# A change to a kernel

A Trainium2 kernel in Tile. Each change is traced through the code before it is run; then its result is given, and at the end why.

## The inputs

From the reference program:

~~~python
D_MODEL = 1024
BATCH = 1
SEQ = 1024
DEPTH = 1
N_META = 16
CHUNK = 64
META_PAD = (-N_META) % CHUNK
GLA_H = 4
GLA_DK = D_MODEL // 2 // GLA_H
GLA_DV = D_MODEL // GLA_H
GLA_LR = 16
GLA_TAU = 16.0
ML_H = 4
ML_DK = D_MODEL // 2 // ML_H
ML_DV = D_MODEL // ML_H
ML_CONV = 4
ML_F_BIAS = 3.0
D_FF = ((8 * D_MODEL // 3) + 127) // 128 * 128
FFN_CONV = 3
EPS = 1e-6
GLA_QK = GLA_H * GLA_DK
GLA_V = GLA_H * GLA_DV
ML_QK = ML_H * ML_DK
ML_V = ML_H * ML_DV
IN_SIZES = (GLA_QK, GLA_QK, GLA_V, GLA_V, GLA_LR,
            ML_QK, ML_QK, ML_V, ML_V, ML_H, ML_H,
            D_MODEL, D_MODEL)
N_IN = sum(IN_SIZES)
kernel_name = 'hybrid_gla_mlstm_convffn_meta'
_drawn_inputs = setup_inputs
def setup_inputs(seed: int = 0) -> dict:
    key = jax.random.key(seed)
    ks = jax.random.split(key, 24)
    nrm = lambda k, shape, s: jax.random.normal(k, shape, jnp.float32) * s
    f_off = sum(IN_SIZES[:10])
    b_in = nrm(ks[4], (DEPTH, N_IN), 0.02)
    b_in = b_in.at[:, f_off:f_off + ML_H].add(ML_F_BIAS)
    return {
        'x': jax.random.normal(ks[0], (BATCH, SEQ, D_MODEL), jnp.float32),
        'meta': nrm(ks[1], (N_META, D_MODEL), 1.0),
        'norm_mix': 1.0 + nrm(ks[2], (DEPTH, D_MODEL), 0.02),
        'w_in': nrm(ks[3], (DEPTH, D_MODEL, N_IN), D_MODEL ** -0.5),
        'b_in': b_in,
        'gla_w_gate': nrm(ks[5], (DEPTH, GLA_LR, GLA_QK), GLA_LR ** -0.5),
        'gla_b_gate': nrm(ks[6], (DEPTH, GLA_QK), 0.02),
        'gla_norm': 1.0 + nrm(ks[7], (DEPTH, GLA_DV), 0.02),
        'ml_conv_w': nrm(ks[8], (DEPTH, ML_CONV, 2 * ML_QK), ML_CONV ** -0.5),
        'ml_conv_b': nrm(ks[9], (DEPTH, 2 * ML_QK), 0.02),
        'ml_norm': 1.0 + nrm(ks[10], (DEPTH, ML_V), 0.02),
        'w_branch_gla': nrm(ks[11], (DEPTH, GLA_V, D_MODEL), GLA_V ** -0.5),
        'w_branch_ml': nrm(ks[12], (DEPTH, ML_V, D_MODEL), ML_V ** -0.5),
        'w_out': nrm(ks[13], (DEPTH, D_MODEL, D_MODEL), D_MODEL ** -0.5),
        'norm_ffn': 1.0 + nrm(ks[14], (DEPTH, D_MODEL), 0.02),
        'ffn_w_up': nrm(ks[15], (DEPTH, D_MODEL, 2 * D_FF), D_MODEL ** -0.5),
        'ffn_conv_w': nrm(ks[16], (DEPTH, FFN_CONV, 2 * D_FF), FFN_CONV ** -0.5),
        'ffn_conv_b': nrm(ks[17], (DEPTH, 2 * D_FF), 0.02),
        'ffn_w_down': nrm(ks[18], (DEPTH, D_FF, D_MODEL), D_FF ** -0.5),
        'norm_final': 1.0 + nrm(ks[19], (D_MODEL,), 0.02),
    }
def setup_inputs(seed=0):
    import zlib
    import numpy as np
    out = dict(_drawn_inputs(seed))
    spreads = {}
    factors = {'norm_mix': 3.16,
     'gla_b_gate': 8.0,
     'gla_norm': 8.0,
     'ml_conv_b': 64.0,
     'ml_norm': 64.0,
     'norm_ffn': 11.501,
     'ffn_conv_b': 11.531,
     'norm_final': 8.065}
    for name, (base, spread) in spreads.items():
        noise = np.random.default_rng([zlib.crc32(name.encode()), seed]).standard_normal(out[name].shape)
        drawn = base * np.exp(spread * noise) if base else spread * noise
        out[name] = __import__('jax').numpy.asarray(drawn.astype(out[name].dtype))
    for name, factor in factors.items():
        out[name] = (out[name] * factor).astype(out[name].dtype)
    return out
~~~

## The kernel

This version passes the check below. Parts that the changes do not touch are left out, as marked.

~~~python
from contextlib import ExitStack, nullcontext
from itertools import islice
import concourse.bass as bass
import concourse.tile as tile
from concourse import mybir
from concourse._compat import with_exitstack
from concourse.masks import make_identity
F32 = mybir.dt.float32
F32R = mybir.dt.float32r
U8 = mybir.dt.uint8
AF = mybir.ActivationFunctionType
OP = mybir.AluOpType
PSUM = bass.MemoryType.PSUM
DRAM = bass.MemoryType.DRAM
P = 128
D = 1024
NM = 16
SEQ = 1024
T = NM + SEQ
NK = D // P
NP = SEQ + 2
# ... lines 22 to 26 left out
NJ = FF // P
# ... lines 28 to 37 left out
def hybrid_kernel(ctx, tc, x, meta, norm_mix, w_in, b_in, gla_w_gate, gla_b_gate, gla_norm,
# ... lines 39 to 52 left out
    wp = wctx.enter_context(tc.tile_pool(name="wp", bufs=3))
# ... lines 54 to 107 left out
    def prep(src, shape, name):
        if name == "gk1":
            raw = hd.tile([P, T], F32, name="wr_" + name, tag="raw", bufs=1)[:, :NK * P].rearrange(
                "p (k n) -> p k n", n=P)
        else:
            raw = wp.tile(shape, F32, name="wr_" + name, tag="wr", bufs=2)
        nc.sync.dma_start(raw, src)
        wH = wp.tile(shape, F32R, name="wH_" + name, tag="wH")
        wL = wp.tile(shape, F32R, name="wL_" + name, tag="wL")
        with tc.issue_after(held[0]) if held else nullcontext():
            copied[:] = [nc.scalar.activation(wH, raw, AF.Copy).ins]
            parted[:] = [nc.vector.tensor_tensor(wL, raw, wH.bitcast(F32), OP.subtract).ins]
        return wH, wL
# ... lines 121 to 123 left out
    def prep_small():
        raw = wp.tile([P, T], F32, name="wr_lr", tag="gst", bufs=1)[:, :NK * 24].rearrange("p (k n) -> p k n", k=NK)
        at = 0
        for p0, off, n in SMALL:
            nc.sync.dma_start(raw[:, :, at:at + n], w_in[:, off:off + n].rearrange("(k p) n -> p k n", p=P))
            h = lr2[:, :, p0:p0 + n]
            nc.scalar.activation(h, raw[:, :, at:at + n], AF.Copy)
            nc.vector.tensor_tensor(lr2[:, :, 64 + p0:64 + p0 + n], raw[:, :, at:at + n], h.bitcast(F32), OP.subtract)
            at += n
    def small_proj():
        U.get(uk["lr"])
# ... lines 135 to 137 left out
        for t0, n in TH_ALL:
            pt = ps.tile([P, 512], F32, name=f"plr{t0}", tag="pj", bufs=3)
            for k in range(NK):
                first, both = (xL, 64), (xH, P)
                for j, (x, m) in enumerate((both, first) if k < NK - 1 else (first, both)):
# ... lines 143 to 153 left out
    def pack():
        lrs, K = decay_in[0], NM + 1
        nc.gpsimd.memset(wgp.bitcast(F32), 0.0)
        src = lrs[64:64 + K, :3 * P]
        for p0 in (0, 32):
            nc.scalar.activation(wgp[p0:p0 + K], src, AF.Copy)
        nc.vector.tensor_tensor(wgp[64:64 + K], src, wgp[0:K].bitcast(F32), OP.subtract)
# ... lines 161 to 165 left out
    class Units:
# ... lines 167 to 171 left out
        def get(self, u, ahead=2):
            while self.done <= min(u + ahead, len(self.specs) - 1):
                with hp(PRI_W if self.done > 2 else 1):
                    spec = self.specs[self.done]
                    self.got[self.done] = prep(*spec) if spec else prep_small()
                self.done += 1
            return self.got[u]
    PRI_W, PRI_E, PRI_Q, PRI_D, PRI_N = 2500, 2500, 600, 600, 400
    U = Units()
    def proj_cm(u, thirds, base, evac, bank=None):
        wH, wL = U.get(u, 1 if u > 2 else 0)
        for at, (t0, n) in enumerate(thirds):
            if u > 2 and at == 1:
                U.get(u, 2)
            pt = bank(t0) if bank else ps.tile([P, 512], F32, name=f"pj{u}_{t0}", tag="pj", bufs=3)
            pairs = ((wH, xH), (wH, xL), (wL, xH))
            steps = [(k, pair) for k in range(NK) for pair in pairs]
            if u < 3 and t0 == 0:
                steps = [(k, pair) for pair in pairs for k in range(NK)]
            for i, (k, (a, b)) in enumerate(steps):
# ... lines 192 to 207 left out
    def proj_v(us, bB, vt, vm):
        U.get(us[0])
        U.get(us[1], 1)
        S = []
        for j in range(2):
            pt = ps.tile([P, 512], F32, name=f"pv{us[j]}_t", tag="pj", bufs=3)
            i = 0
            for k in range(NK):
                wH, wL = (w[:, k % 4, P * j:P * (j + 1)] for w in U.got[us[k // 4]])
                for a, b in ((wH, xH), (wL, xH), (wH, xL)):
# ... lines 218 to 242 left out
        for c in range(2, NC):
# ... lines 244 to 246 left out
            for k in range(NK):
                wH, wL = U.got[us[k // 4]]
                for a, b in ((xH, wH), (xH, wL), (xL, wH)):
# ... lines 250 to 259 left out
    def u_cm(w, n0, name):
        return U.add(wsrc(w, 0, NK, n0, P), [P, NK, P], name)
    def u_v(n0, name):
        return [U.add(wsrc(w_in, 4 * g, 4, n0, DV), [P, 4, DV], f"{name}{g}") for g in range(2)]
    uk, uq, uv, ugb = {}, {}, {}, {}
    TAIL, COVER, END = (0, 1, 2), (3, 4), (7,)
    def head_units(s):
# ... lines 267 to 270 left out
        if s == 0:
            uk[1] = u_cm(w_in, O_GK + P, "gk1")
            uk["lr"] = U.add()
# ... lines 274 to 286 left out
        small.append((dst, bass.AP(tensor=ap.tensor, offset=ap.offset + off, ap=[[P, n], [1, P]])))
# ... lines 288 to 368 left out
    def turn_x(i):
        c0 = NM + P * (i - 1)
        for g in range(2):
# ... lines 372 to 375 left out
            with hp(40):
                h4 = xH[:, 4 * g:4 * g + 4, c0:c0 + P]
                rounded = nc.scalar.activation(h4, tp, AF.Copy)
                l4 = xL[:, 4 * g:4 * g + 4, c0:c0 + P]
# ... lines 380 to 392 left out
        pt = ps.tile([P, P], F32, name=f"idle{name}", tag="ot", bufs=2)
        for _ in range(n):
# ... lines 395 to 401 left out
        r1s, _ = stat_x(1)
# ... lines 403 to 417 left out
    with tc.issue_after(loads[1]), tc.issue_after(squared[0]), tc.issue_after(rest[0]):
        U.get(0, 0)
        weighed = parted[0]
    hold(rounded.ins)
    with tc.issue_after(loads[1]), tc.issue_after(rest[0]):
        U.get(1, 0)
# ... lines 424 to 427 left out
    with tc.issue_after(weighed):
# ... lines 429 to 433 left out
        with tc.issue_after(loads[3]), tc.issue_after(squared[0]), tc.issue_after(sized[0]):
            U.get(2, 0)
# ... lines 436 to 446 left out
    with tc.issue_after(last.ins):
# ... lines 448 to 457 left out
        for i, b in enumerate((16, 8, 4, 2, 1)):
            mf = mfs[:, P * (i + 1):P * (i + 2)]
            nb = P // (2 * b)
            for odd in range(2):
                half = mf[:, 64 * odd:64 * odd + 64].rearrange("p (n w) -> p n w", w=b)
                for base, sg in (((P - 1) * odd, -1), (b - 1 - (P - 1) * odd, 1)):
                    masked = nc.gpsimd.affine_select(out=half, in_=half, compare_op=OP.is_ge, fill=0.0, base=base,
# ... lines 465 to 467 left out
    def keep_masks():
        nc.vector.tensor_copy(flip, mfs[:, :P])
        for i, b in enumerate((16, 8, 4, 2, 1)):
# ... lines 471 to 483 left out
    def key_query_proj(s):
        h = s % 4
        hh = heads.setdefault(s, {})
        if s < 4:
# ... lines 488 to 491 left out
            if s == 0:
# ... lines 493 to 497 left out
                for i, _ in enumerate(small_proj()):
# ... lines 499 to 539 left out
    def merge_gate_b(j, bank=None, st=None):
        if st is None:
            st = wp.tile([P, T], F32, name=f"gb{j}", tag="gst", bufs=1)
        yield from proj_cm(ugb[j], TH_POST, T0, lambda p, t0, n: nc.scalar.activation(
            st[:, t0:t0 + n], p, AF.Copy), bank)
        nc.scalar.dma_start(gsc["b"][j], st[:, :NP])
    tsc = [dram.tile([4, P, 4, n], F32, name=f"tsc{n}") for n in (258, 256)]
    def token_sums(k, queue):
# ... lines 548 to 550 left out
        def whole(dst, i, c0):
            nc.gpsimd.tensor_tensor(dst, xH[:, i, c0:c0 + 514].bitcast(F32), xL[:, i, c0:c0 + 514].bitcast(F32), OP.add)
# ... lines 553 to 563 left out
        for i, src in enumerate((b[0], b[1], a[1], a[0])):
            for p in range(2):
                stored = queue.dma_start(tsc[p][i, :, k], src[:, 258 * p:258 * p + 258 - 2 * p])
# ... lines 567 to 569 left out
    half = [(m, c) for m in range(NP2) for c in range(2)]
    def half_load(pool, tag, w=256):
        m, c = half.pop(0)
        if w == 256:
            t = pool.tile([P, T], F32, name=f"ts{m}{c}", tag=tag, bufs=1)[:, :D] if pool else tag
        else:
            c //= w
            t = pool.tile([P, 4 * w], F32, name=f"tq{m}{c}", tag=tag, bufs=1)
        t = t.rearrange("p (i n) -> p i n", i=4)
        for k in range(2):
            nc.gpsimd.dma_start(t[:, 2 * k:2 * k + 2], w_dn[P * (2 * m + k):P * (2 * m + k + 1), :].rearrange(
                "p (i n) -> p i n", i=2)[:, :, w * c:w * c + w])
        return t, m, c, w
    def half_sums(t, m, c, w):
        for o, a, b in ((0, 1, 0), (1, 3, 1), (3, 3, 0), (2, 2, 3)):
            nc.gpsimd.tensor_tensor(t[:, o], t[:, a], t[:, b], OP.subtract)
        for i in range(2):
            nc.gpsimd.dma_start(tdn[i][m][:, :, w * c:w * c + w], t[:, 2 * i:2 * i + 2])
    raw_s = hd.tile([P, T], F32R, name="raw_s", tag="raw", bufs=1)
# ... lines 589 to 640 left out
        for _ in range(5):
# ... lines 642 to 656 left out
    def post(s, oraw, om, sc):
        h = s % 4
        g = "g" if s < 4 else "m"
        after = rooted[0]
# ... lines 661 to 668 left out
        for _ in range({3: 2, 6: 3}.get(s, 3)):
            yield
        dst = osc[g][2 * h:2 * h + 2].rearrange("t (q i) n -> i (t q) n", i=32)
        for j in range(2):
# ... lines 673 to 677 left out
            if 4 <= s < 6:
                if j == 0:
                    with tc.issue_after(after.ins):
                        t = half_load(wp, "gst")
                else:
                    half_sums(*t)
# ... lines 684 to 690 left out
    def stacked(dst, src):
        for p0 in (0, 32):
            nc.scalar.activation(dst[p0:p0 + NM], src, AF.Copy)
        nc.vector.tensor_tensor(dst[64:64 + NM], src, dst[:NM].bitcast(F32), OP.subtract)
    def state(name):
        return hd.tile([P, DV + 1], F32, name=name, tag="S", bufs=4)
    def first_decay():
# ... lines 698 to 709 left out
        half = NM + SEQ // 2
        with hp(PRI_E), tc.issue_after(exped.ins), tc.issue_after(lowest.ins):
            for c in (slice(0, half), slice(half, T)):
# ... lines 713 to 715 left out
    def decay(s):
# ... lines 717 to 723 left out
        if s == 3:
            for i, p0 in enumerate((32, 64)):
# ... lines 726 to 728 left out
        for pt, t0, n in pre:
# ... lines 730 to 738 left out
    def gla(s):
# ... lines 740 to 749 left out
        def split_raw(name, raw=raws[0]):
            t = wtile(name, F32R)
            h, l = t[:, :512], t[:, 512:SEQ]
            nc.scalar.activation(h, raw, AF.Copy)
            split_.append(nc.vector.tensor_tensor(l, raw, h.bitcast(F32), OP.subtract).ins)
            return h, l
        def column_sums(pt, hl):
            for i, x in enumerate(hl):
# ... lines 758 to 800 left out
        def level(b, after=None):
# ... lines 802 to 810 left out
            src = [lv(t, b)[:, :, 0, :] for t in (kv, bcv)]
            if b < 32:
                e = pk[:, :512].rearrange("p (i n h w) -> p i n h w", n=64 // b, h=2, w=b)
                pe = [e[:, :, :, 0, :], e[:, :, ::-1, 1, ::-1]]
                src = [[t.rearrange("p (i c n h w) -> p i c n h w", c=2, n=64 // b, h=2, w=b)[:, :, c, :, 0, :]
                        for c in range(2)] for t in (kv, bcv)]
            else:
                pe, src = [pe], [[t] for t in src]
            early = list(zip(pe, *src))
# ... lines 820 to 825 left out
            for eng, (e, k, _) in zip((nc.gpsimd, nc.vector), early):
                eng.tensor_tensor(e, e, k, OP.mult)
# ... lines 828 to 834 left out
        for b in (1, 2, 4, 8, 16, 32, 64):
            if len(made) > (2 if s == 0 else 1):
                c, pk = made.pop(0)
# ... lines 838 to 842 left out
        if len(made) > 2:
            c, pk = made.pop(0)
# ... lines 845 to 852 left out
        c, pk = made.pop(0)
# ... lines 854 to 858 left out
        (_, pk), = made
# ... lines 860 to 949 left out
    def mlstm(s):
# ... lines 951 to 960 left out
        MB = hd.tile([P, T], F32, name=f"MB{s}", tag="raw", bufs=1)
# ... lines 962 to 1069 left out
    def step(gens):
        if gens:
            try:
                next(gens[0])
            except StopIteration:
                gens.pop(0)
# ... lines 1076 to 1084 left out
        for _ in gen:
# ... lines 1086 to 1104 left out
    def product(out, a, b, n, start, stop):
        for k in range(4):
            for j, (x, y) in enumerate(((a[0], b[0]), (a[0], b[1]), (a[1], b[0]))):
# ... lines 1108 to 1110 left out
    def piece(pool, name, p, us_, u2, A, B):
        n = (W0, W1)[p]
        V, X, Y, Z = (pool.tile([P, 512], F32, name=f"{b}{name}_{p}", tag=f"{b}{p}") for b in "VXYZ")
# ... lines 1114 to 1132 left out
        with hp(PRI_E):
            evicted["U"] = nc.scalar.activation(u2, X[:, :n], AF.Copy).ins
# ... lines 1135 to 1138 left out
        prod(Z, "A22", "T4", False, True)
# ... lines 1140 to 1144 left out
    gs = gs_ctx.enter_context(tc.tile_pool(name="gs", bufs=1, side="right", reuse_waits="tile"))
# ... lines 1146 to 1153 left out
    def gate_weights(q):
        rg, ru = (gs.tile([P, NK, P], F32, name=f"gw{i}{q}", tag="wr3") if (2 * q + i) % 3 == 2 else
                  wp.tile([P, NK, P], F32, name=f"gw{i}{q}", tag="wr", bufs=2) for i in range(2))
        for r, g in ((rg, GATES[2 * q]), (ru, GATES[2 * q + 1])):
            nc.sync.dma_start(r, wsrc(w_in, 0, NK, g[0], P))
        def split(src, h, l):
            nc.scalar.activation(h, src, AF.Copy)
            nc.vector.tensor_tensor(l, src, h.bitcast(F32), OP.subtract)
# ... lines 1162 to 1171 left out
        split(rg, *t)
# ... lines 1173 to 1175 left out
        nc.vector.tensor_tensor(s3, rg[:, 0:4], ru[:, 0:4], OP.subtract)
        nc.vector.tensor_tensor(ru[:, 0:4], ru[:, 0:4], ru[:, 4:8], OP.add)
        a["S1"], a["S3"] = halves(place("SA"))
        split(ru[:, 0:4], *a["S1"])
        split(s3, *a["S3"])
        yield
        nc.vector.tensor_tensor(rg[:, 0:4], ru[:, 0:4], rg[:, 0:4], OP.subtract)
        nc.vector.tensor_tensor(rg[:, 4:8], rg[:, 4:8], rg[:, 0:4], OP.subtract)
        t = place("SB")
        split(rg, *t)
        a["S2"], a["S4"] = halves(t)
        yield
        t = gs.tile([P, NK, P], F32R, name=f"gA22{q}", tag="A22")
        a["A22"] = t[:, 0:4], t[:, 4:8]
        split(ru[:, 4:8], *a["A22"])
# ... lines 1191 to 1198 left out
    def token_blocks():
# ... lines 1200 to 1205 left out
        for p, c in enumerate((slice(0, W0), slice(W0, 514))):
# ... lines 1207 to 1214 left out
    def gate_block(name, p):
        c0, n = W0 * p, (W0, W1)[p]
        if name[0] == "T":
            return [t[:, :, c0:c0 + n] for t in TB[int(name[1]) - 1]]
        k0, c0 = 4 * int(name[1]) - 4, c0 + T0 + 512 * int(name[2]) - 512
        return [t[:, k0:k0 + 4, c0:c0 + n] for t in (xH, xL)]
# ... lines 1221 to 1224 left out
        _, _, _, g, j = GATES[2 * q + i]
# ... lines 1226 to 1228 left out
    def gate_finish(q):
        for i, u in enumerate(gu.pop(q)):
# ... lines 1231 to 1249 left out
    def gate_bank(name):
        return lambda t0: psG.tile([P, 512], F32, name=f"{name}_{t0}", tag=cover.pop(0))
# ... lines 1252 to 1254 left out
        for _ in range(3):
            weights_step(0)
    for i, j in enumerate(COVER):
# ... lines 1258 to 1260 left out
    for q in range(NG):
        gu[q] = [row(f"gu0{q}", "u0", 2),
                 first_row if q == 1 else row(f"gu1{q}", "o1" if q % 2 else "u1")]
        for p in range(2):
            g = piece(psG, f"g{q}", p, gu[q], u2, WP[q], gate_block)
            next(g)
            for again in (True, False):
                if p == 1:
                    with nullcontext() if q else tc.issue_after(opening["Z"]):
                        weights_step(q + 1)
                if again:
                    next(g)
            last = (q, p) == (NG - 1, 1)
            if behind_ and not last:
                next(behind_)
            if p == 0:
                weights_step(q)
                if q:
                    gate_finish(q - 1)
                    weights_step(q + 1)
                else:
                    with tc.issue_after(evicted["V"]), tc.issue_after(evicted["X"]):
                        token_splits(1, (0, 2))
            next(g)
            if last:
                next(behind_)
            if p == 0 and q == 0:
                opening = dict(evicted)
                with tc.issue_after(evicted["U"]), tc.issue_after(evicted["Z"]):
                    token_splits(1, (1, 3))
# ... lines 1291 to 1297 stand in the diff
        ugb[j] = u_cm(w_in, O_GB + P * j, f"gb{j}")
    gate_finish(NG - 1)
    gs_ctx.close()
    mix_ctx = ctx.enter_context(ExitStack())
    r2_ctx = ctx.enter_context(ExitStack())
    r2 = r2_ctx.enter_context(tc.tile_pool(name="r2", bufs=1, side="right", reuse_waits="tile"))
    psF = ctx.enter_context(tc.tile_pool(name="psF", bufs=1, space=PSUM, reuse_waits="tile"))
    ubg = [[u_cm(w_bg, P * j, f"bg{hf}{j}") for j in range(NK)] for hf in range(2)]
    def bank(name, tag):
        return psF.tile([P, 512], F32, name=name, tag=tag)
    def part(h, l):
        x = nc.scalar.activation(h, l.bitcast(F32), AF.Copy)
        nc.vector.tensor_tensor(l, l.bitcast(F32), h.bitcast(F32), OP.subtract)
        return x
    og = {}
    def load_half(hf, groups):
        og[hf] = [], []
        k0 = 0
        for h, l in groups:
            n = h.shape[1]
            c = slice(514 * hf, 514 * hf + h.shape[2])
            last = nc.sync.dma_start(l.bitcast(F32), otd["g"][k0:k0 + n, :, c].rearrange("k p c -> p k c"))
            x = part(h, l)
            k0 += n
            for k in range(n):
                og[hf][0].append(h[:, k])
                og[hf][1].append(l[:, k])
        return last, x
    yg = []
    def merge_tile(j):
        yg.append(r2.tile([P, T], F32, name=f"yg{j}", tag=f"Y{j}")[:, :NP])
        nc.gpsimd.dma_start(yg[j], gsc["a"][j])
    merge_tile(0)
    first_half = [r2.tile([P, NK, 514], F32R, name=f"og{p}0", tag=f"O{p}1") for p in "HL"]
    loaded, split = load_half(0, [[x[:, k:k + 2] for x in first_half] for k in range(0, NK, 2)])
    for j in END:
        wH, wL = U.get(ugb[j], 0)
        pts = [bank(f"pe{j}_{i}", tag) for i, tag in enumerate(("V1", "X1", "Y1"))]
        gb = r2.tile([P, T], F32, name=f"gb{j}", tag="hn", bufs=1)[:, :NP]
        for pt, (t0, n) in zip(pts, TH_POST):
            for k in range(NK):
                for i, (a, b) in enumerate(((wH, xH), (wH, xL), (wL, xH))):
                    nc.tensor.matmul(pt[:, :n], a[:, k, :], b[:, k, T0 + t0:T0 + t0 + n],
                                     start=(k == 0 and i == 0), stop=(k == NK - 1 and i == 2))
        with tc.issue_after(split.ins):
            for pt, (t0, n) in zip(pts, TH_POST):
                nc.scalar.activation(gb[:, t0:t0 + n], pt[:, :n], AF.Copy)
        nc.scalar.dma_start(gsc["b"][j], gb)
    r1_ctx.close()
    r1b_ctx = ctx.enter_context(ExitStack())
    r1b = r1b_ctx.enter_context(tc.tile_pool(name="r1b", bufs=1, reuse_waits="tile"))
    hold(evicted["U"])
    U.get(ubg[0][0], 1)
# ... lines 1351 to 1371 stand in the diff
        return queue.dma_start(dst.bitcast(F32), otd["m"][k0:k0 + 4, :, c0:c0 + (W0, W1)[p]].rearrange("k p c -> p k c"))
    def om_first(p, pool, tags):
        n = (W0, W1)[p]
        h, l = (pool.tile([P, 16, n], F32R, name=f"om{x}{p}a", tag=tag) for x, tag in zip("HL", tags))
        for i, name in enumerate(("B21", "B11", "T1", "T3")):
            OB[name, p] = h[:, 4 * i:4 * i + 4], l[:, 4 * i:4 * i + 4]
        for name, src in (("T1", "B12"), ("T3", "B22"), ("B11", "B11"), ("B21", "B21")):
            om_raw(OB[name, p][1], src, p)
    def om_sums(p):
        n = (W0, W1)[p]
        tags = (wp, "gst"), (r2, "hn")
        a, b = (pool.tile([P, T], F32, name=f"o{x}{p}", tag=tag, bufs=1)[:, :4 * n].rearrange("p (k n) -> p k n", n=n)
                for x, (pool, tag) in zip("ab", tags))
        b11, b21, b12, b22 = (OB[x, p][1].bitcast(F32) for x in ("B11", "B21", "T1", "T3"))
        def parts_of(name, src):
            h, l = OB[name, p]
            nc.scalar.activation(h, src, AF.Copy)
            nc.vector.tensor_tensor(l, src, h.bitcast(F32), OP.subtract)
        nc.vector.tensor_tensor(a, b22, b12, OP.subtract)
        nc.vector.tensor_tensor(b, a, b11, OP.add)
        nc.sync.dma_start(omt[p][0], b)
        parts_of("T3", a)
        nc.vector.tensor_tensor(a, b21, b, OP.subtract)
        nc.sync.dma_start(omt[p][1], a)
        part(*OB["B21", p])
# ... lines 1397 to 1399 left out
    def om_rest(p, pool, tags):
        n = (W0, W1)[p]
        h, l = (pool.tile([P, 12 if tag == "gL6" else 16, n], F32R, name=f"om{x}{p}b", tag=tag) for x, tag in zip("HL", tags))
        for i, name in enumerate(("T2", "B22", "T4")):
# ... lines 1404 to 1412 left out
    def bm_weights(q):
        rg, ru = (wp.tile([P, NK, P], F32, name=f"bw{i}{q}", tag="wr", bufs=2) for i in range(2))
        for i, r in enumerate((rg, ru)):
            nc.sync.dma_start(r, wsrc(w_bm, 0, NK, 512 * i + P * q, P))
        def split(src, h, l):
            nc.scalar.activation(h, src, AF.Copy)
            nc.vector.tensor_tensor(l, src, h.bitcast(F32), OP.subtract)
# ... lines 1420 to 1425 left out
            return [(t[0][:, 4 * i:4 * i + 4], t[1][:, 4 * i:4 * i + 4]) for i in range(2)]
        a = WB_[q] = {}
        t = place("A1")
        split(rg, *t)
        a["A11"], a["A12"] = halves(t)
        yield
        nc.vector.tensor_tensor(s3, rg[:, 0:4], ru[:, 0:4], OP.subtract)
        nc.vector.tensor_tensor(ru[:, 0:4], ru[:, 0:4], ru[:, 4:8], OP.add)
        a["S1"], a["S3"] = halves(place("SA"))
        split(ru[:, 0:4], *a["S1"])
        split(s3, *a["S3"])
        yield
        late = nc.gpsimd if q else nc.vector
        late.tensor_tensor(rg[:, 0:4], ru[:, 0:4], rg[:, 0:4], OP.subtract)
        late.tensor_tensor(rg[:, 4:8], rg[:, 4:8], rg[:, 0:4], OP.subtract)
        t = place("SB")
        split(rg, *t)
        a["S2"], a["S4"] = halves(t)
        yield
        a["A22"] = [rest_of[1][0][:, 512 * i:512 * i + 512].rearrange("p (k n) -> p k n", n=P) for i in range(2)]
        split(ru[:, 4:8], *a["A22"])
        yield
    NQ = NK // 2
    bsteps = [bm_weights(q) for q in range(NQ)]
    def bm_step(q):
# ... lines 1451 to 1461 stand in the diff
                load_half(1, [(h[:, 0:3], l[:, 0:3]), (h[:, 3:6], l[:, 3:6]), (h[:, 6:8], l2)])
                om_first(0, r2, ("OH0", "OL0"))
        if j == 3:
            with tc.issue_after(parted[0]), tc.issue_after(copied[0]):
                om_sums(0)
        if j == 5:
            om_first(1, r1b, ("aH", "aL"))
# ... lines 1469 to 1475 stand in the diff
            for name in ("T2", "B22", "T4"):
                part(*OB[name, 0])
        if j == 2:
            with tc.issue_after(parted[0]), tc.issue_after(copied[0]):
                om_sums(1)
        if j > 5:
            bm_step(0)
    bm_step(0)
    ub = r2.tile([P, T], F32, name="bu", tag="hn", bufs=1)[:, :4 * W0].rearrange("p (a b) -> p a b", b=W0)
    sb0 = wp.tile([P, T], F32, name="sb0", tag="gst", bufs=1)[:, :4 * W0].rearrange("p (h j n) -> p h j n", h=2, j=2)
    yH, yL = ([None, None] for _ in "HL")
    om_rest(1, r1b, ("gH", "gL6"))
    for name in ("T2", "B22", "T4"):
        part(*OB[name, 1])
    sbs = [sb0, r1b.tile([P, 2, 2, 256], F32, name="sb1", tag="gL2")]
    def bm_dst(p):
        n = (W0, W1)[p]
        return ub[:, 0, :n], ub[:, 1, :n], ub[:, 2, :256], ub[:, 3, :256]
    def bm_gates(q, p):
        n, s = (W0, W1)[p], sbs[p]
        for h in range(2):
            c0 = 512 * h + W0 * p
            nc.sync.dma_start(s[:, h, :, :n], gsc["b"][q:q + 5:4, :, c0:c0 + n].rearrange("j p c -> p j c"))
        for j in range(2):
            nc.scalar.activation(s[:, :, j, :n], s[:, :, j, :n], AF.Sigmoid, bias=cc(C_GB + q + 4 * j))
    def bm_finish(q, p, which):
        n = (W0, W1)[p]
        last = q == NQ - 1
        for i in which:
# ... lines 1505 to 1508 left out
            y = yg[q + 4 * j][:, 512 * h + W0 * p + n - w:512 * h + W0 * p + n]
            nc.vector.tensor_tensor(u, u, z, OP.mult)
            (nc.vector if last else nc.gpsimd).tensor_tensor(y, u, y, OP.add)
    def y_split(j, i, whole=True):
        y = yg[j]
        if i:
            spans = [(y[:, 2:NP].rearrange("p (h q w) -> p h q w", h=2, q=2)[:, :, 1, :], slice(0, 2), slice(0, 256))]
        elif whole:
# ... lines 1517 to 1556 left out
                    for j in (3, 7):
                        y_split(j, 0, False)
    uo = [[[U.add(wsrc(w_o, 4 * g, 4, DV * n, DV), [P, 4, DV], f"wo{i}{n}{g}") for g in range(2)]
           for n in range(4)] for i in range(2)]
    y_place(1)
    r1b_ctx.close()
    rb = mix_ctx.enter_context(tc.tile_pool(name="rb", bufs=1, reuse_waits="tile"))
    hacc = [None] * (NC + 1)
    for t in (0, 1, 5, 2, 6, 3, 7, 4, 8):
        if t:
            y_split(t - 1, 1)
        a = r2.tile([P, T], F32, name=f"h{t}", tag=f"Y{t - 1}") if t else rb.tile([P, T], F32, name="h0", tag="T12")
        if t == 0:
            nc.sync.dma_start(a[:2, :D], meta[T0:NM, :])
        else:
            nc.gpsimd.dma_start(a[:, :D], x[P * (t - 1):P * t, :])
        hacc[t] = a
    gffn = wp.tile([P, T], F32, name="gffn", tag="gst", bufs=1)[:, :D]
    nc.sync.dma_start(gffn, rowb(norm_ffn, 0, D))
    hsc = dram.tile([NC, P, D], F32, name="hsc")
    hss = const.tile([P, NC + 1, 4], F32, name="hss")
    nc.vector.memset(hss, 0.0)
    def second_piece():
        for p in "HL":
            Bt[p, 1] = r2.tile([P, 16, W1], F32R, name=f"B{p}1t", tag=f"O{p}0")
            t = r2.tile([P, 16, W1], F32R, name=f"B{p}1r", tag=f"O{p}1")
# ... lines 1583 to 1589 stand in the diff
    Br, Bt = {}, {}
    for p in "HL":
        t = rb.tile([P, 28, W0], F32R, name=f"B{p}0", tag=f"B{p}0")
        Br[p, 0], Bt[p, 0] = t[:, :12, :], t[:, 12:, :]
    halo = const.tile([P, NK, 2], F32, name="halo")
    hT = {}
    parts = []
    def norm2a(t):
        n = 2 if t == 0 else P
        if t:
            nc.sync.dma_start(hsc[t - 1], hacc[t][:, :D])
        ss = const.tile([P, 1], F32, name=f"hs{t}", tag="hs", bufs=2)
        nc.vector.tensor_reduce(ss, hss[:, t, :], mybir.AxisListType.X, OP.add)
        v = const.tile([P, 1], F32, name=f"hv{t}", tag="hv", bufs=2)
        nc.vector.tensor_scalar(v, ss, 1.0 / D, EPS, OP.mult, OP.add)
        rs = const.tile([P, 1], F32, name=f"hr{t}", tag="hr", bufs=2)
        nc.gpsimd.tensor_tensor(rs, v, mhalf, OP.pow)
        hn = r2.tile([P, T], F32, name=f"hn{t}", tag="hn", bufs=1)[:, :D]
        nc.vector.scalar_tensor_tensor(hn[:n], hacc[t][:n, :D], rs[:n], gffn[:n], OP.mult, OP.mult)
        return hn
    def norm2b(t, hn):
        n = 2 if t == 0 else P
        if t:
            hT[t] = r2.tile([P, NK, 130], F32, name=f"hT{t}", tag=f"Y{t - 1}")
            if t == 1:
                nc.vector.tensor_copy(hT[1][:, :, 0:2], halo)
# ... lines 1616 to 1622 left out
            dst = hT[t][:, 4 * g:4 * g + 4, 2:130] if t else halo[:, 4 * g:4 * g + 4, :]
            nc.scalar.activation(dst, tp[:, :, :n], AF.Copy)
    def combos(i):
        p, c0 = i // 2, 128 * (i % 2) + (2 if i == 1 else 0)
        o, w = (0, 130) if i == 0 else (2, 128)
        A, B = hT[1 + i][:, :, o:130], hT[5 + i][:, :, o:130]
        t12, t34 = (rb.tile([P, 8, 130], F32, name=f"T{g}_{i}", tag=f"T{g}")[:, :, :w] for g in (12, 34))
        def block(dst, r0, n, src):
            h = dst["H", p][:, r0:r0 + n, c0:c0 + w]
            nc.scalar.activation(h, src, AF.Copy)
            x = nc.vector.tensor_tensor(dst["L", p][:, r0:r0 + n, c0:c0 + w], src, h.bitcast(F32), OP.subtract)
            parts.append(x)
        if p:
            block(Br, 0, 8, A)
        nc.vector.tensor_tensor(t12[:, 0:4], B[:, 0:4], A[:, 0:4], OP.subtract)
        nc.vector.tensor_tensor(t12[:, 4:8], B[:, 4:8], t12[:, 0:4], OP.subtract)
        nc.vector.tensor_tensor(t34[:, 0:4], B[:, 4:8], B[:, 0:4], OP.subtract)
        nc.vector.tensor_tensor(t34[:, 4:8], A[:, 4:8], t12[:, 4:8], OP.subtract)
        jobs = ((Br, 0, 8, A), (Br, 8, 4, B[:, 4:8]), (Bt, 0, 8, t12), (Bt, 8, 8, t34))
        if i == 2:
            jobs = jobs[1:]
        if i == 3:
            jobs = ((Bt, 0, 4, t12[:, 0:4]), (Bt, 8, 4, t34[:, 0:4]), (Bt, 4, 4, t12[:, 4:8]),
                    (Br, 8, 4, B[:, 4:8]), (Bt, 12, 4, t34[:, 4:8]))
        for job in jobs:
            block(*job)
    nth = 0
    PAIRS = {}
    def prep_pair(q):
        late = nc.gpsimd if q > 1 else nc.vector
        rg = wp.tile([P, NK, P], F32, name=f"rg{q}", tag="wr", bufs=2)
        nc.sync.dma_start(rg, wsrc(w_up, 0, NK, P * q, P))
        ru = wp.tile([P, NK, P], F32, name=f"ru{q}", tag="wr", bufs=2)
        nc.sync.dma_start(ru, wsrc(w_up, 0, NK, FF + P * q, P))
        sa = r2.tile([P, NK, P], F32, name=f"SA{q}", tag="Y0")
        sb = r2.tile([P, NK, P], F32, name=f"SB{q}", tag="Y4")
        def split(src, h, l, eng=nc.vector):
            nc.scalar.activation(h, src, AF.Copy)
            eng.tensor_tensor(l, src, h.bitcast(F32), OP.subtract)
        def two(src, name):
            nonlocal nth
            nth += 1
            if nth % 4 == 0:
                h, l = spare["H"], spare["L"]
            else:
                h, l = (wp.tile([P, NK, P], F32R, name=f"{p}{name}_{q}", tag="w" + p) for p in "HL")
            split(src, h, l)
            return [(h[:, 4 * i:4 * i + 4], l[:, 4 * i:4 * i + 4]) for i in range(2)]
        a = PAIRS[q] = {}
        a["A11"], a["A12"] = two(rg, "A1")
        yield
        nc.vector.tensor_tensor(sa[:, 0:4], ru[:, 0:4], ru[:, 4:8], OP.add)
        nc.vector.tensor_tensor(sa[:, 4:8], rg[:, 0:4], ru[:, 0:4], OP.subtract)
        a["S1"], a["S3"] = two(sa, "SA")
        yield
        late.tensor_tensor(sb[:, 0:4], sa[:, 0:4], rg[:, 0:4], OP.subtract)
        late.tensor_tensor(sb[:, 4:8], rg[:, 4:8], sb[:, 0:4], OP.subtract)
        a["S2"], a["S4"] = two(sb, "SB")
        yield
        raw = spare["raw"]
        nc.sync.dma_start(raw, wsrc(w_up, 4, 4, FF + P * q, P))
        t = r2.tile([P, NK, P], F32R, name=f"A22_{q}", tag="Y1")
        a["A22"] = t[:, 0:4], t[:, 4:8]
        split(raw, *a["A22"], late)
        yield
    us = {}
    BLOCK = {"B11": (Br, 0), "B21": (Br, 4), "B22": (Br, 8), "T1": (Bt, 0), "T2": (Bt, 4), "T3": (Bt, 8), "T4": (Bt, 12)}
    def up_block(name, p):
        src, r0 = BLOCK[name]
        return [src[x, p][:, r0:r0 + 4] for x in "HL"]
    adr = [dram.tile([NP2, 2, P, n, 256], F32, name=f"adr{i}") for i, n in enumerate((4, 3))]
    even = []
    def up_piece(q, p):
        if p == 0:
            us[q] = [r2.tile([P, T], F32, name=f"ug{q}", tag="Y5"), r2.tile([P, T], F32, name=f"uu{q}", tag="Y2")] \
                if q % 2 == 0 else [rb.tile([P, T], F32, name=f"u{i}{q}", tag=f"T{g}") for i, g in enumerate((12, 34))]
        return piece(psF, f"u{q}", p, us[q], spare["u2"], PAIRS[q], up_block)
    def gate_pair(q):
        cv = []
        for i, (u, tag) in enumerate(zip(us[q], ("Y6", "Y3"))):
            jj = q + NJ * i
            y = r2.tile([P, T], F32, name=f"cv{q}_{i}", tag=tag)[:, :SEQ]
            nc.scalar.activation(y, u[:, 2:NP], AF.Identity, bias=fc[:, 3, jj:jj + 1], scale=fc[:, 2, jj:jj + 1])
            for j in (1, 0):
                nc.vector.scalar_tensor_tensor(y, u[:, j:SEQ + j], fc[:, j, jj:jj + 1], y, OP.mult, OP.add)
            cv.append(y)
        g, u_ = cv
        nc.scalar.activation(g, g, AF.Silu)
        a = r2.tile([P, T], F32, name=f"a{q}", tag="hn" if q % 2 else "Y7", bufs=1)[:, :SEQ]
        nc.vector.tensor_tensor(a, g, u_, OP.mult)
        m = q // 2
        eng = nc.sync if q < NJ - 1 else nc.gpsimd
        def store(ph, i, src):
            eng.dma_start(adr[ph][m][:, :, i, :].rearrange("r p c -> p r c"), src.rearrange("p (r c) -> p r c", r=2))
# ... lines 1717 to 1720 left out
        e = even.pop()
# ... lines 1722 to 1727 left out
        for ph, i, src in ((0, 1, a[:, :512]), (1, 2, a[:, 512:]), (0, 2, s1), (0, 3, s3), (1, 0, s2), (1, 1, s4)):
            store(ph, i, src)
    hn = []
    def spare_row():
        t = wp.tile([P, T], F32, name="u2raw", tag="gst", bufs=1)
        spare["u2"] = t[:, :2 * W0].rearrange("p (a b) -> p a b", b=W0)
        spare["raw"] = t[:, 2 * W0:2 * W0 + 512].rearrange("p (k n) -> p k n", n=P)
    def second_norm():
        u, a = hn.pop(0)
# ... lines 1737 to 1741 left out
    def out_product(pt, t, us_, ks, n):
        pc, hf, t0 = (t - 1) % 4 // 2, (t - 1) // 4, 128 * ((t - 1) % 2)
        at = slice(t0 + 2 - 2 * pc, t0 + 2 - 2 * pc + P)
        for k in ks:
            wH, wL = U.got[us_[k // 4]]
            yh, yl = yH[pc][:, k, hf, at], yL[pc][:, k, hf, at]
            for i, (a, b) in enumerate(((yh, wH), (yh, wL), (yl, wH))):
                nc.tensor.matmul(pt[:, :DV], a, b[:, k % 4, :],
                                 start=(k == 0 and i == 0), stop=(k == NK - 1 and i == 2))
    def first_product(pt, j, us_, ks):
        for k in ks:
            wH, wL = (w[:, k % 4, P * j:P * (j + 1)] for w in U.got[us_[k // 4]])
            yh, yl = yH[0][:, k, 0], yL[0][:, k, 0]
            for i, (a, b) in enumerate(((wH, yh), (wL, yh), (wH, yl))):
# ... lines 1756 to 1761 left out
        pt, p0 = po_bank(n, 1, "Y0"), po_bank(n, 0, "Z0")
# ... lines 1763 to 1779 left out
    first_rows = rb.tile([P, T], F32, name="first_rows", tag="T34")[:, :516]
    for n in range(4):
        us_ = uo[0][n]
        for u in us_:
            U.get(u)
        c0, c1, p5, p6 = (po_bank(n, t, tag) for t, tag in (("c0", "X1"), ("c1", "V0"), (5, "X0"), (6, "V1")))
        low, high = range(NK // 2), range(NK // 2, NK)
        for ks in ((0, 4, 1, 5), (2, 6, 3), (7,)) if n == 0 else [range(NK)]:
            for j, pt in enumerate((c0, c1)):
# ... lines 1789 to 1814 left out
    for n in range(4):
        for u in uo[1][n]:
            U.get(u)
        for it, t in enumerate([3, 7, 4, 8]):
# ... lines 1819 to 1821 left out
            elif it == 2:
                pts = [po_bank(n, x, tag) for x, tag in ((4, "Y0"), (8, "Z0"))]
                for ks in (low, high):
                    out_product(pts[0], 4, uo[1][n], ks, n)
                    if ks == low:
                        out_product(pts[1], 8, uo[1][n], ks, n)
                pt = pts[0]
            else:
                pt = pts[1]
# ... lines 1831 to 1842 left out
        for _ in range(3):
            prep_step(0)
    spare_row()
    prep_step(0)
    half[:] = [(m, 128 * i + 256 * c) for m, c in half for i in range(2)]
    quarter = []
    behind = None
    for q in range(NJ):
        for p in range(2):
            g = up_piece(q, p)
            if q == 0 and p == 0:
                next(g)
                second_norm()
                next(g)
                next(g)
                second_norm()
                next(g)
                with tc.issue_after(parts[-1].ins):
                    prep_step(1)
                continue
            next(g)
            if p == 1:
                prep_step(q + 1)
            next(g)
            if p == 1:
                prep_step(q + 1)
            last = (q, p) == (NJ - 1, 1)
            if behind and not last:
                next(behind)
            if p == 1 and quarter:
                half_sums(*quarter.pop())
            if p == 0:
                prep_step(q)
                gate_pair(q - 1)
                prep_step(q + 1)
                if half:
                    quarter.append(half_load(rb, "quarter", P))
            next(g)
            if last:
                next(behind)
            behind = g
    next(behind)
    PHASES = ((("V", 1, (0, 1)), ("X", 0, (0, 0)), ("Y", 2, (1, 0)), ("Z", 3, (1, 1))),
              (("X", 0, (0, 1)), ("Y", 1, (1, 0)), ("Z", 2, (0, 0))))
    seq = [(r, ph, m) for r in range(2) for ph in range(2) for m in range(NP2)]
    KEPT = (NP2 - 2, NP2 - 1)
    at = seq.index((1, 0, 0))
    seq[at:at + NP2] = [(1, 0, m) for m in KEPT + tuple(m for m in range(NP2) if m not in KEPT)]
    class Places:
        def __init__(self, rows_):
            self.wH, self.wL, (self.aH, self.aL) = rows_[0:2], rows_[2:4], rows_[4:6]
    queued = []
    def transfer(dst, s):
        with tc.issue_after(queued[0].ins) if queued else nullcontext():
            queued[:] = [nc.sync.dma_start(dst, s)]
    def fill(i, pl, weights=True, amid=None):
        r, ph, m = seq[i]
        jobs = []
        if weights:
            j, raw = (0, 1)[ph], raw_tile(i)
            n = (1024, 512)[ph]
            if ph:
                transfer(raw[:, :n], w_dn[P * (2 * m + 1):P * (2 * m + 2), 512:1024])
            else:
                transfer(raw.rearrange("p (k n) -> p k n", k=2), wsrc(w_dn, 2 * m, 2, 0, 512))
            jobs.append((pl.wH[j], pl.wL[j], raw, n, None))
            j = 1 - j
            jobs.append((pl.wH[j], pl.wL[j], pl.wL[j].bitcast(F32), 1024, tdn[ph][m].rearrange("p j c -> p (j c)")))
        jobs.append((pl.aH, pl.aL, pl.aL.bitcast(F32), (1024, 768)[ph], adr[ph][m][r].rearrange("p j c -> p (j c)")))
        for at, (h, l, raw, n, s) in enumerate(jobs):
            if amid and at == len(jobs) - 1:
                amid()
            h, l, raw = h[:, :n], l[:, :n], raw[:, :n]
            if s is not None:
                transfer(raw, s)
            nc.scalar.activation(h, raw, AF.Copy)
            filled[i] = nc.vector.tensor_tensor(l, raw, h.bitcast(F32), OP.subtract).ins
# ... lines 1920 to 1924 left out
    def down(i, j, which="VXYZ", c=slice(0, 512)):
# ... lines 1926 to 1928 left out
        for b, ai, (wt, wn) in PHASES[ph]:
# ... lines 1930 to 1932 left out
            wH, wL = (x[wt][:, 512 * wn:512 * wn + 512] for x in (pl.wH, pl.wL))
            for k, (p, q) in enumerate(((aH, wH), (aH, wL), (aL, wH))):
# ... lines 1935 to 1937 left out
    for i, (r, ph, m) in enumerate(seq):
# ... lines 1939 to 1943 left out
    def wtiles(i, tags):
        return [wp.tile([P, D], F32R, name=f"dw{i}{n}", tag=tag, bufs=2 if tag == "wr" else None)
                for n, tag in enumerate(tags)]
    def row6(t):
        return Places([t[:, k, :] for k in range(6)])
    def raw_tile(i):
        if i < 6 or i % 2 == 0:
            return wp.tile([P, D], F32, name=f"rd{i}", tag="wr", bufs=2)
        return rb.tile([P, T], F32, name=f"rd{i}", tag="T12" if i % 4 == 1 else "T34")[:, :D]
    def home_first(i):
        y = [r2.tile([P, T], F32R, name=f"dy{k}", tag=k, bufs=1 if k == "hn" else None)[:, :D]
             for k in ("Y0", "Y4", "hn", "Y5")]
        h, l = wtiles(i, ("wH", "wL"))
        return Places([y[0], y[1], l, y[2], h, y[3]])
    def home_weights(i):
        return Places(wtiles(i, ("wH", "wL") * 3))
    def home_blocks(p):
        return lambda i: row6(rb.tile([P, 6, D], F32R, name=f"db{i}", tag=f"B{p}0"))
    ring = [home_first, home_blocks("H"), home_blocks("L")]
    with hp(PRI_D):
        for i in range(FIRST):
            used[i] = ring[i](i)
            with tc.issue_after(evicted["U"]) if i == 0 else nullcontext():
# ... lines 1967 to 1989 left out
    def add(acc, h, bank):
        nc.vector.tensor_tensor(acc[:, h], bank, acc[:, h], OP.add)
# ... lines 1992 to 1997 left out
    def finish(r, j):
        acc = acc_of(r, j)
        end = (r, j) == (1, 1)
        if end:
            f0 = rb.tile([P, T], F32, name="f0", tag="T12")[:, :D]
# ... lines 2003 to 2005 left out
        def root(i, cols=None):
            v = const.tile([P, 1], F32, name=f"fv{r}{j}{i}", tag="hv", bufs=2)
            nc.vector.tensor_scalar(v, ss[i][:, i:i + 1], 1.0 / D, EPS, OP.mult, OP.add)
            for c in cols or [1 - i]:
# ... lines 2010 to 2023 left out
        with hp(400 if j == 0 else 200):
# ... lines 2025 to 2036 left out
            elif r:
                scaled(0)
            if end:
                for c, q in zip((0, 2), QUARTERS):
# ... lines 2041 to 2065 left out
    def ahead(i):
        nonlocal fetched
        while fetched < min(i + 1 + AHEAD, len(seq)):
            r, ph, m = seq[fetched]
            with hp(PRI_F):
                pl = ring[0](fetched)
                again = (r, ph) == (1, 0) and m in KEPT
                if again:
                    pl.wH, pl.wL = kept[m]
# ... lines 2075 to 2078 left out
                if (r, ph) == (0, 0) and m in KEPT:
                    kept[m] = pl.wH, pl.wL
                    back.append(ring.pop(0))
                else:
                    ring.append(ring.pop(0))
# ... lines 2084 to 2121 left out
def kernel(**inputs):
# ... lines 2123 to 2129 left out
    for name in _INS:
        a = _np.ascontiguousarray(inputs[name])
        arrays[f"in_{name}_dram"] = a
        args.append(nc.dram_tensor(f"in_{name}_dram", a.shape, _mybir.dt.from_np(a.dtype), kind="ExternalInput").ap())
    for i, (shape, dtype) in enumerate(_OUTS):
        dt = _mybir.dt.from_np(_np.dtype(dtype))
        args.append(nc.dram_tensor(f"out_{i}_dram", shape, dt, kind="ExternalOutput").ap())
# ... lines 2137 to 2140 left out
~~~

## The check

Each version is built for the chip and then run in the instruction-level simulator with its race detector on. The run must end, and the outputs must be finite and agree with the reference within bounds. A version can fail by a data race, a semaphore race, a deadlock, NaN or inf, wrong values, a read of memory that it has not written, or a refusal by the build. The simulator fills memory that was never written with NaN and refuses most reads of bytes that still belong to an earlier tile. Tile gives a tile its slot at its first write; tiles of one tag take their slots in the order in which the code first writes them, while other ready work may be reordered; a deadlock over slots is found when the kernel is built.

## Change 1, to the kernel above

~~~diff
--- before.py
+++ after.py
@@ -1291,7 +1291,7 @@
                     weights_step(1)
             behind_ = g
         if q >= NK:
-            for _ in range((2, 1, 1, 1, 0)[q - NK]):
+            for _ in range((2, 2, 1, 1, 0)[q - NK]):
                 half_sums(*half_load(gs, "o0"))
     next(behind_)
     for j in END:
@@ -1351,21 +1351,23 @@
     hold(split.ins)
     U.get(ubg[0][0], 2)
     hold()
-    def bg_tile(hf, j, kouter):
-        wH, wL = U.get(ubg[hf][j])
+    def bg_tiles(hf, js, kouter):
+        ws = [U.get(ubg[hf][j]) for j in js]
         tags = ("V0", "X0"), ("Y0", "Z0"), ("V1", "X1"), ("Y1", "Z1")
-        pts = [bank(f"bg{hf}{j}_{i}", tag) for i, tag in enumerate(tags[j % 4])]
+        pts = [[bank(f"bg{hf}{j}_{i}", tag) for i, tag in enumerate(tags[j % 4])] for j in js]
         cols = ((0, W0), (W0, 256)) if hf == 0 else ((0, 256), (256, 256))
-        for k, i in [(k, i) for k in range(NK) for i in range(2)] if kouter else \
-                    [(k, i) for i in range(2) for k in range(NK)]:
+        steps = [(k, t, i) for t in range(len(js)) for i in range(2) for k in range(NK)]
+        for k, t, i in sorted(steps, key=lambda s: s[0]) if kouter else steps:
             c0, n = cols[i]
+            wH, wL = ws[t]
             for x, (a, b) in enumerate(((wH, og[hf][0]), (wH, og[hf][1]), (wL, og[hf][0]))):
-                nc.tensor.matmul(pts[i][:, :n], a[:, k, :], b[k][:, c0:c0 + n],
+                nc.tensor.matmul(pts[t][i][:, :n], a[:, k, :], b[k][:, c0:c0 + n],
                                  start=(k == 0 and x == 0), stop=(k == NK - 1 and x == 2))
         with hp(PRI_E):
-            for pt, (c0, n) in zip(pts, cols):
-                z = yg[j][:, 514 * hf + c0:514 * hf + c0 + n]
-                nc.vector.tensor_tensor(z, pt[:, :n], z, OP.mult)
+            for t, j in enumerate(js):
+                for pt, (c0, n) in zip(pts[t], cols):
+                    z = yg[j][:, 514 * hf + c0:514 * hf + c0 + n]
+                    nc.vector.tensor_tensor(z, pt[:, :n], z, OP.mult)
     OB, rest_of, omt = {}, {}, [dram.tile([2, P, 4, n], F32, name=f"omt{n}") for n in (W0, W1)]
     def om_raw(dst, name, p, queue=nc.sync):
         k0, c0 = 4 * int(name[1]) - 4, 512 * int(name[2]) - 512 + W0 * p
@@ -1451,11 +1453,14 @@
         if q < NQ:
             next(bsteps[q])
     for j in range(NK):
-        for i in ((1, 2, 3, 4), (), (), (5,), (6,), (7,), (), ())[j]:
-            merge_tile(i)
+        if j < NK - 1:
+            merge_tile(j + 1)
         opened = nc.scalar.activation(yg[j], yg[j], AF.Sigmoid, bias=cc(C_GA + j))
-        bg_tile(0, j, j < 1)
         if j == 1:
+            bg_tiles(0, (0, 1), True)
+        elif j:
+            bg_tiles(0, (j,), False)
+        if j == 2:
             with tc.issue_after(opened.ins), tc.issue_after(loaded.ins):
                 h = r1b.tile([P, NK, 512], F32R, name="ogH1", tag="gH")
                 l, l2 = (r1b.tile([P, n, 512], F32R, name=f"ogL1{n}", tag=f"gL{n}") for n in (6, 2))
@@ -1469,7 +1474,7 @@
     s3 = r1b.tile([P, 4, P], F32, name="bS3", tag="S3")
     u2 = r1b.tile([P, W0], F32, name="bu2", tag="u2")[:, None, :].to_broadcast([P, 2, W0])
     for j in range(NK):
-        bg_tile(1, j, False)
+        bg_tiles(1, (j,), False)
         if j == 0:
             om_rest(0, r2, ("OH1", "OL1"))
         if j == 1:
@@ -1583,7 +1588,7 @@
             Br[p, 1] = t[:, :12, :]
             spare[p] = t[:, 12:, :].rearrange("p a (b n) -> p (a b) n", n=P)
     spare_block = rb.tile([P, 28 * W0], F32, name="spare_block", tag="BH0")
-    hz = [half_load(None, spare_block[:, 1024 * i:1024 * i + 1024]) for i in range(5)]
+    hz = [half_load(None, spare_block[:, 1024 * i:1024 * i + 1024]) for i in range(3)]
     for z in hz:
         half_sums(*z)
     spare = {}
~~~

### Trace

1. Hunks in order.
 - Gate loop: the tuple `(2, 1, 1, 1, 0)` becomes `(2, 2, 1, 1, 0)`, so q = NK+1 does one more `half_sums(*half_load(gs, "o0"))`. It touches list `half`, gs tag `o0` and DRAM `tdn`.
 - `bg_tile` becomes `bg_tiles(hf, js, kouter)`. It can run several j at once over psF banks V0, X0, Y0, Z0 and weight tags wH/wL.
 - Merge loop: `merge_tile(j + 1)` once per trip, tiles 0 and 1 run together at j = 1, and `load_half(1, ...)` with `om_first(0, ...)` moves from j = 1 to j = 2.
 - Second half: `bg_tiles(1, (j,), False)`.
 - `hz` takes 3 halves in place of 5, in `spare_block`.

2. Gate loop slot. Does the extra half in `o0` (bufs=1) block? At q = 9 the first trip loads, subtracts on GpSimd and stores. The second tile's first write then waits for the first tile's release, which needs only that earlier store. Everything it waits on is earlier on the GpSimd queue, so there is no cycle. `[:, :D]` viewed as i=4, n=256 is unchanged.

3. `bg_tiles(0, (0, 1), True)`, weights. `U.get(ubg[0][0])` adds nothing, because `U.get(ubg[0][0], 2)` has already prepared units 0, 1 and 2. `U.get(ubg[0][1])` prepares unit 3, a fourth wH tile in a pool of `bufs=3`, ahead of unit 0's matmuls in the text. Is that a deadlock? Unit 3's first write waits for the release of unit 0, whose last readers are the TensorE matmuls of this call. Those need units 0 and 1, the og tiles and four banks, none of them from unit 3. The matmuls can be scheduled while the copy waits, so the wait ends. `hold()` has emptied `held`, so no added edge reaches unit 3. Raw tag `wr` (2 slots) frees as units 1 and 2 are split.

4. Banks and accumulation. j = 0 takes V0, X0 and j = 1 takes Y0, Z0: four tiles, four banks, columns 258 and 256, each under 512 fp32. The stable sort gives, for k = 0: (0,0,0), (0,0,1), (0,1,0), (0,1,1); then k = 1 in the same order; last k = 7. `start` falls on k = 0, x = 0 of each tile and `stop` on k = 7, x = 2. The Trainium skill's PSUM page says a starting matmul clears bits over its own 2 KiB bank, so four open groups in four banks do not clear one another. With one j, `steps` is i outer and k inner, as the old list was.

5. Evacuation. `z` reads `yg[0]` and `yg[1]`. Trip j = 0 appends yg[1] and applies the sigmoid to yg[0]; trip j = 1 appends yg[2] and applies it to yg[1]; the products come afterwards. A middle trip, j = 4, appends yg[5] and multiplies yg[4]. Trip j = 6 appends yg[7]; j = 7 appends nothing and uses yg[7]. Each tile is loaded once, from `gsc["a"][j]`. The multiply has one PSUM input and one SBUF input, which is legal for VectorE.

6. Moved load. `og[1]` is first read in `bg_tiles(1, ...)`, after the loop, so j = 2 is early enough. `om_sums(0)` at j = 3 reads `OB["B11", 0]` and the others, written by `om_first(0, ...)` at j = 2. `opened` there is the sigmoid of yg[2], traced earlier in the same trip. `loaded` is older. No edge points backwards.

7. `hz`. Three slices of 1024 use 3072 of the 28 × 258 = 7224 columns of `spare_block`, within bounds. Tag BH0 is handed on after the stores.

8. Do the halves still add up? D_FF = ((8192//3)+127)//128·128 = 2816, so NJ = 22. `adr` and `m = q // 2` pair the rows, so NP2 = 11, and `half = [(m, c) for m in range(NP2) for c in range(2)]` holds 22 entries.
 Printed pops before the up projection: `if 4 <= s < 6` with `j == 0` gives 2; the gate loop gave 5 and now gives 6; `hz` gave 5 and now gives 3. The total was 12 and is now 11, leaving 10 before and 11 now. No other `half_load` call is printed; a pop in omitted lines cannot be excluded.

9. Quarters. `half[:] = [(m, 128 * i + 256 * c) for m, c in half for i in range(2)]` doubles the remainder: 20 before, 22 now. The consumer is `if half: quarter.append(half_load(rb, "quarter", P))` under `if p == 0`. For q = 0, p = 0 the branch ends in `continue`, so trips are q = 1..21, which is 21 pops at one each. Before: 20 pops at q = 1..20, and q = 21 found an empty list. Now: q = 1 takes the first, q = 11 the eleventh, q = 21 the twenty-first, popped by `half_sums(*quarter.pop())` at p = 1. One entry remains.

10. Which entry is it? The order is m-major, so the last is (10, 256·1 + 128·1) = (10, 384), giving column index c = 3 with w = 128. Its `half_sums` would write `tdn[i][10][:, :, 384:512]` for i = 0, 1. After the loop come `next(behind)` and `PHASES`; nothing printed drains `half`.

11. Is that region read? `seq` contains every (r, ph, m), m = 10 included. `fill` does `tdn[ph][m].rearrange("p j c -> p (j c)")` with 1024 columns, that is both j and all 512 columns. For (0, 0, 10) this DMA reads columns 384:512 of both rows, which no instruction has written. The bytes go into `pl.wL[j]` and are split by ScalarE and VectorE for the down matmuls. No tile dependency orders them, since no writer exists.

12. Weighing. The `bg_tiles` regrouping, the moved loads and the extra `o0` tile all close. The lost quarter does not depend on schedule: 22 quarters meet 21 takers, and `fill` reads a never-written part of DRAM `tdn`. The forecast is a read of unwritten memory in the down projection; its NaN would be the consequence. The remaining doubt is a pop of `half` in omitted lines, which would bring the count down to 20.

Verdict before the run: it reads memory that it has not written, or goes out of bounds (chance of passing: 23 in 100).

### Result

The version produced NaN or inf.

~~~text
NonfiniteError: tdn0_428 has 32768 nan elements, 25%
~~~

## Trying a fix

Step 10 found it: quarter (10, 384) has no taker. One quarter is 128 partitions × 2 rows × 128 columns = 32768 elements, 25% of the 128 × 2 × 512 that `fill` reads as `tdn[0][10]`, as reported. `range(3)` drops two halves where the gate loop gained one; a repair must place the twelfth half.

~~~diff
--- before.py
+++ after.py
@@ -1589,5 +1589,5 @@
             spare[p] = t[:, 12:, :].rearrange("p a (b n) -> p (a b) n", n=P)
     spare_block = rb.tile([P, 28 * W0], F32, name="spare_block", tag="BH0")
-    hz = [half_load(None, spare_block[:, 1024 * i:1024 * i + 1024]) for i in range(3)]
+    hz = [half_load(None, spare_block[:, 1024 * i:1024 * i + 1024]) for i in range(4)]
     for z in hz:
         half_sums(*z)
~~~

The early halves become 2 + 6 + 4 = 12, so 10 remain and give 20 quarters for 21 takers, as in the passing kernel. Four slices use 4096 of the 7224 columns of `spare_block`, fewer than the old five. The extra gate half, the paired tiles and the moved loads stay. What remains is a second fault that the NaN stopped from showing, which seems unlikely. Chance of passing: 92 in 100.

The patched version passed the check.

The pass fits the count: 20 quarters meet 21 takers, the last finding `half` empty. The patch cures the fault, though no chip ran the patched version. It gives up one of the two halves that the change took from `hz`. "a repair must place the twelfth half" is too strict: one more quarter taker would also do. The 6 in the sum 2 + 6 + 4 rests on `NG`, which is not printed; the fifth entry is 0, so only the first four must be used, and the one quarter missing in the failing run fits that.

## Why change 1 failed

The deciding rule is from the code: every element that `fill` reads from `tdn` needs a writer, and `if half` guards against too few quarters but not against too many. Before the change 20 quarters met 21 takers, so that guard covered the only mismatch. A chip would be harmed too: no instruction writes those values, so whatever bytes that memory holds enter the down product.

The trace in hindsight. Step 9 decided it with its count of quarters against takers; step 10 named the entry and step 11 the reader. These hold. Step 12 ranked the unwritten read first, with NaN as its consequence, and the run reported the NaN.

The doubt of steps 8 and 12, an unprinted pop of `half` that would bring the quarters down to 20, is settled by the failing run: exactly one quarter is missing. Step 3 rested on `hold()` emptying `held`, whose body is left out; the patched version passed with that call order unchanged.

To carry over. When a change moves work between takers of a shared list, sum the takers over every stage and compare with the list's length after each split, the last consumer loop's real trip count included.
